# A change to a kernel

A Trainium2 kernel in raw Bass for eight cores. Each change is traced through the code before it is run; then its result is given, and at the end why.

## The inputs

From the reference program:

~~~python
D_MODEL = 1024
BATCH = 32
SEQ = 256
DEPTH = 1
DEC_BATCH = 4
DEC_SEQ = 2048
PAST_LEN = 512
GRID_W = 64
N_HEADS = 8
HEAD_DIM = 64
D_ATT = N_HEADS * HEAD_DIM
N_POOL_GROUPS = 4
POOL_WINDOWS = (2, 4, 8, 16)
D_POOL = 512
POOL_GROUP_DIM = D_POOL // N_POOL_GROUPS
N_BRANCHES = 2
D_IN = D_POOL + 3 * D_ATT + N_BRANCHES * D_MODEL
D_FF = 2816
NA_KH = 8
NA_KW = 16
Q_BLOCK = 128
N_MOD = 9
EPS = 1e-6
NEG = -1e30
kernel_name = "hybrid_pool_natten_macaron_step"
def setup_inputs(seed: int = 0) -> dict:
    key = jax.random.key(seed)
    ks = jax.random.split(key, 32)
    f32 = jnp.float32
    def nrm(k, shape, scale=1.0):
        return jax.random.normal(k, shape, f32) * scale
    def gain(k, shape):
        return 1.0 + 0.1 * jax.random.normal(k, shape, f32)
    D = D_MODEL
    return {
        "x_prompt": nrm(ks[0], (BATCH, SEQ, D)),
        "x_sample": nrm(ks[1], (DEC_BATCH, DEC_SEQ, D)),
        "cache_k": nrm(ks[2], (DEC_BATCH, DEPTH, PAST_LEN, N_HEADS, HEAD_DIM)),
        "cache_v": nrm(ks[3], (DEC_BATCH, DEPTH, PAST_LEN, N_HEADS, HEAD_DIM)),
        "c": nrm(ks[4], (DEC_BATCH, D)),
        "c_ctx": nrm(ks[5], (D,)),
        "w_ada": nrm(ks[6], (DEPTH, D, N_MOD * D), D ** -0.5),
        "b_ada": nrm(ks[7], (DEPTH, N_MOD * D), 0.02),
        "g_ff1": gain(ks[8], (DEPTH, D)),
        "w_ff1_in": nrm(ks[9], (DEPTH, D, 2 * D_FF), D ** -0.5),
        "w_ff1_out": nrm(ks[10], (DEPTH, D_FF, D), D_FF ** -0.5),
        "g_mix": gain(ks[11], (DEPTH, D)),
        "w_in": nrm(ks[12], (DEPTH, D, D_IN), D ** -0.5),
        "q_gain": gain(ks[13], (DEPTH, HEAD_DIM)),
        "k_gain": gain(ks[14], (DEPTH, HEAD_DIM)),
        "w_pool": nrm(ks[15], (DEPTH, N_POOL_GROUPS, POOL_GROUP_DIM, POOL_GROUP_DIM), POOL_GROUP_DIM ** -0.5),
        "pool_scale": gain(ks[16], (DEPTH, D_POOL)),
        "rpb": nrm(ks[17], (DEPTH, N_HEADS, 2 * NA_KH - 1, 2 * NA_KW - 1), 0.1),
        "w_br_pool": nrm(ks[18], (DEPTH, D_POOL, D), D_POOL ** -0.5),
        "w_br_att": nrm(ks[19], (DEPTH, D_ATT, D), D_ATT ** -0.5),
        "w_out": nrm(ks[20], (DEPTH, D, D), D ** -0.5),
        "g_ff2": gain(ks[21], (DEPTH, D)),
        "w_ff2_in": nrm(ks[22], (DEPTH, D, 2 * D_FF), D ** -0.5),
        "w_ff2_out": nrm(ks[23], (DEPTH, D_FF, D), D_FF ** -0.5),
    }
~~~

## The kernel

This version passes the check below. Parts that the changes do not touch are left out, as marked.

~~~python
import contextlib
import numpy as np
import concourse.bass as bass
import concourse.mybir as mybir
from concourse.bass_utils import run_bass_kernel_spmd
F32 = mybir.dt.float32
BF16 = mybir.dt.bfloat16
AF = mybir.ActivationFunctionType
ALU = mybir.AluOpType
D = 1024
DFF = 2816
NJ = DFF // 128
# ... lines 13 to 16 left out
NOWN = NTOK_P + NTOK_S
# ... lines 18 to 25 left out
TT_ALL = [(0, 512, 0), (512, 512, 0), (1024, 512, 1), (1536, 512, 1), (2048, 256, 1)]
# ... lines 27 to 70 left out
class Prog:
# ... lines 72 to 83 left out
    def claim(self, off, nbytes, keys):
        lo, hi = off, off + nbytes
        toks = {}
        keep = []
        for (l, h, rs) in self.regions:
            if l >= hi or h <= lo:
                keep.append((l, h, rs))
                continue
            for r in rs:
                r.dead = True
                for t in ([r.writer] if r.writer is not None else []) + r.readers:
                    if toks.get(t.sem, 0) < t.val:
                        toks[t.sem] = t.val
            if l < lo:
                keep.append((l, lo, rs))
            if h > hi:
                keep.append((hi, h, rs))
        new = []
        for k in keys:
            r = Res()
            r.readers = [Tok(s, v) for s, v in toks.items()]
            self.res[k] = r
            new.append(r)
        keep.append((lo, hi, new))
        self.regions = keep
# ... lines 109 to 119 left out
    def emit(self, eng, fn, reads=(), writes=(), deps=(), inc=True, dma_sem=None):
        toks = [t for t in deps if t is not None]
        for r in list(reads) + list(writes):
            assert not r.dead, "use of a buffer whose memory was given away"
        for r in reads:
            if r.writer is not None:
                toks.append(r.writer)
        for w in writes:
            if w.writer is not None:
                toks.append(w.writer)
            toks.extend(w.readers)
        need = {}
        for t in toks:
            if eng == "pe" and t.sem == "pe":
                continue
            if need.get(t.sem, 0) < t.val:
                need[t.sem] = t.val
        waits = []
        seen = self.seen[eng]
        for s, v in need.items():
            if seen.get(s, 0) >= v:
                continue
            seen[s] = v
            waits.append((s, v))
        if dma_sem is not None:
            self.sem(dma_sem)
            self.cnt[dma_sem] += 16
            tok = Tok(dma_sem, self.cnt[dma_sem])
            incspec = (dma_sem, 16)
        elif inc:
            self.cnt[eng] += 1
            tok = Tok(eng, self.cnt[eng])
            incspec = (eng, 1)
        else:
            tok = Tok(eng, self.cnt[eng] + 1)
            incspec = None
        self.streams[eng].append((waits, fn, incspec))
        for r in reads:
            r.readers.append(tok)
        for w in writes:
            w.writer = tok
            w.readers = []
        return tok
# ... lines 163 to 189 left out
def weave(main, total_main, side, total_side):
    m = s = 0.0
    alive = True
    for cost in main:
        m += cost
        while alive and s * total_main < m * total_side:
            try:
                s += next(side)
            except StopIteration:
                alive = False
    for _ in side:
        pass
def weave_gen(main, total_main, side, total_side):
    m = s = 0.0
    alive = True
    for cost in main:
        m += cost
        yield cost
        while alive and s * total_main < m * total_side:
            try:
                c = next(side)
            except StopIteration:
                alive = False
                break
            s += c
            yield c
    for c in side:
        yield c
# ... lines 218 to 220 left out
class PsumPool:
    def __init__(self, P, banks, name):
        self.P = P
        self.banks = banks
        self.i = 0
        self.name = name
    def next(self):
        b = self.banks[self.i % len(self.banks)]
        self.i += 1
        return b
def build_program():
    nc = bass.Bass("TRN2", target_bir_lowering=False)
    es = contextlib.ExitStack()
    def din(name, shape):
        return nc.dram_tensor(name, list(shape), F32, kind="ExternalInput").ap()
    def dout(name, shape):
        return nc.dram_tensor(name, list(shape), F32, kind="ExternalOutput").ap()
# ... lines 238 to 252 left out
    xs_d = nc.dram_tensor("xspill", [128, 4 * 4096], F32, kind="Internal").ap()
    with es:
        arena_t = es.enter_context(nc.sbuf_tensor("arena", [128, NARENA], F32))
        psum_t = es.enter_context(nc.psum_tensor("ps", [128, 4096], F32))
        P = Prog(nc, es)
        A = Arena(arena_t[:, :], NARENA)
        XT = [A.take(8 * 512 * 4, F32, "p (c t) -> p c t", c=8) for _ in range(4)]
        XN = A.take(8 * NALL * 2, BF16, "p (c t) -> p c t", c=8)
# ... lines 261 to 268 left out
        banks = [P.R("bank", i) for i in range(8)]
        poolA = PsumPool(P, [0, 1, 2, 3], "A")
        poolB = PsumPool(P, [4, 5], "B")
        poolC = PsumPool(P, [6, 7], "C")
# ... lines 273 to 282 left out
        def _wload(u):
            s = u % NSLOT
            src = wts[wsched[u][1], :, :]
            wtok.append(P.emit("pool", lambda e: e.dma_start(out=WR[:, s, :], in_=src),
                               writes=[wslot_res[s]], dma_sem="w%d" % s))
        def _wpump():
            while wstate["next_load"] < len(wsched):
# ... lines 290 to 313 left out
        def plan_ff(which, bi, parts=("ffg", "ffu", "ffd")):
            j0, nj = ff_blocks[bi]
# ... lines 316 to 334 left out
        def plan_win(half, nm):
            for u in range(2):
                plan(("win", half, nm, u), ("win", WCOL[nm] + u))
        def plan_merge(half, jps):
            for jp in jps:
                plan(("g0", half, jp), ("win", 8 + jp))
                plan(("br", half, jp), ("br", jp))
                plan(("g1", half, jp), ("win", 12 + jp))
# ... lines 343 to 352 stand in the diff
        plan_merge(1, [0])
        plan_wo(0)
        plan_merge(1, [1, 2, 3])
        plan_wo(1)
        for bi in range(len(ff_blocks)):
            plan_ff(1, bi)
        def mm(out, lhsT, rhs, start, stop, reads, writes, inc, sgc=False):
            if sgc:
                return P.emit("pe", lambda e: e.matmul(out, lhsT=lhsT, rhs=rhs, start=start, stop=stop,
                                                       skip_group_check=True),
                              reads=reads, writes=writes, inc=inc)
            return P.emit("pe", lambda e: e.matmul(out, lhsT=lhsT, rhs=rhs, start=start, stop=stop),
                          reads=reads, writes=writes, inc=inc)
        def actv(out, in_, func, reads, writes, bias=None, scale=None):
            kw = {}
            if bias is not None:
                kw["bias"] = bias
            if scale is not None:
                kw["scale"] = scale
            return P.emit("act", lambda e: e.activation(out=out, in_=in_, func=func, **kw),
                          reads=reads, writes=writes)
        def vtt(out, in0, in1, op, reads, writes):
            return P.emit("dve", lambda e: e.tensor_tensor(out=out, in0=in0, in1=in1, op=op),
                          reads=reads, writes=writes)
        def vstt(out, in0, scalar, in1, op0, op1, reads, writes):
            return P.emit("dve", lambda e: e.scalar_tensor_tensor(out=out, in0=in0, scalar=scalar, in1=in1,
                                                                   op0=op0, op1=op1),
                          reads=reads, writes=writes)
        def vts(out, in0, s1, op0, reads, writes, s2=None, op1=None):
            if op1 is None:
                return P.emit("dve", lambda e: e.tensor_scalar(out=out, in0=in0, scalar1=s1, scalar2=None, op0=op0),
                              reads=reads, writes=writes)
            return P.emit("dve", lambda e: e.tensor_scalar(out=out, in0=in0, scalar1=s1, scalar2=s2,
                                                            op0=op0, op1=op1), reads=reads, writes=writes)
        def vcopy(out, in_, reads, writes):
            return P.emit("dve", lambda e: e.tensor_copy(out=out, in_=in_), reads=reads, writes=writes)
        def vrecip(out, in_, reads, writes):
            return P.emit("dve", lambda e: e.reciprocal(out=out, in_=in_), reads=reads, writes=writes)
        def vmemset(ap, val, writes):
            return P.emit("dve", lambda e: e.memset(ap, val), writes=writes)
        def sp_dma(out, in_, sem, reads=(), writes=()):
            return P.emit("sp", lambda e: e.dma_start(out=out, in_=in_), reads=reads, writes=writes, dma_sem=sem)
# ... lines 395 to 426 left out
        def load_mix_consts():
            sp_dma(GAINS, gainT[:, :], "gains", writes=[r_gains])
            sp_dma(CST, cst_d[:, :], "const", writes=[r_const])
            P.emit("pool", lambda e: e.dma_start(out=WPOOL, in_=w_pool.rearrange("g c d -> c g d")),
                   writes=[r_wpool], dma_sem="wpool")
            P.emit("pool", lambda e: e.dma_start(out=IDENT, in_=id_d[:, :]), writes=[r_ident], dma_sem="ident")
            vts(QG, GAINS[:, 0:1], 0.125, ALU.mult, [r_gains], [r_mc])
        oX = [0, 16384, 32768, 49152]
        oS = A.off * 4
        oYT = oS + 8192
        oRS = oYT + 8192
        oTB = oRS + 4096
        oF = oTB + 4096
        oXH = oF + 8192
        oG = oXH + 8256
        assert oG + 28672 <= NARENA * 4, (oG + 28672, NARENA * 4)
        def mem(off, nbytes, dtype, pattern=None, **dims):
            assert off % 4 == 0 and nbytes % 4 == 0
            v = arena_t[:, off // 4:(off + nbytes) // 4]
            if dtype == BF16:
                v = v.bitcast(BF16)
            if pattern is not None:
                v = v.rearrange(pattern, **dims)
            return v
        XH = mem(oXH, 8 * NHALO * 4, F32, "p (c t) -> p c t", c=8)
        RS = mem(oRS, 4096, F32, "p (s t) -> p s t", s=2)
        TB = mem(oTB, 4096, F32, "p (s t) -> p s t", s=2)
        HB = mem(oF, 4096, BF16, "p (s j t) -> p s j t", s=2, j=2)
        SIL = mem(oF + 4096, 4096, F32, "p (s t) -> p s t", s=2)
        TMP8 = mem(oG, 16384, F32, "p (s t) -> p s t", s=8)
        def claim_ff():
            P.claim(oF, 4096, [("hb", s, j) for s in range(2) for j in range(2)])
            P.claim(oF + 4096, 4096, [("sil", s) for s in range(2)])
        def claim_x(tt):
            off = oX[tt] if tt < 4 else oXH
            P.claim(off, 16384 if tt < 4 else 8192, [("x", c, tt) for c in range(8)])
        for tt in range(5):
            claim_x(tt)
        claim_ff()
        def claim_rs():
            P.claim(oRS, 4096, [("rs", s) for s in range(2)])
            P.claim(oTB, 4096, [("tb", s) for s in range(2)])
        claim_rs()
        P.claim(oG, 16384, [("tb8", s) for s in range(8)])
        def xview(c, t0, n):
            if t0 < NOWN:
                return XT[t0 // 512][:, c, t0 % 512:t0 % 512 + n]
# ... lines 474 to 478 left out
        def load_x_tile(tt, after=None):
            t0, n, _c = TT_ALL[tt]
            dst = XT[tt] if t0 < NOWN else XH
            src = xin[:, 8 * t0:8 * (t0 + n)].rearrange("p (c t) -> p c t", c=8)
            for c in range(0, 8, 4):
                P.emit("sp", lambda e, c=c: e.dma_start(out=dst[:, c:c + 4, :], in_=src[:, c:c + 4, :]),
                       writes=[rx(cc, t0) for cc in range(c, c + 4)], deps=[after], dma_sem="x%d_%d" % (tt, c))
# ... lines 486 to 490 left out
        def ada_mm(us, acc=None):
            b, blks = acc or (poolC.next(), [])
# ... lines 493 to 520 left out
                         [r_mod, r_gn], [r_der[i]])
            else:
                vts(DER[:, i, :, :], srcv, 0.5, ALU.mult, [r_mod], [r_der[i]])
        def ptt(out, in0, in1, op, reads, writes):
            return P.emit("pool", lambda e: e.tensor_tensor(out=out, in0=in0, in1=in1, op=op),
                          reads=reads, writes=writes)
        def pts(out, in0, s1, reads, writes):
            return P.emit("pool", lambda e: e.tensor_scalar(out=out, in0=in0, scalar1=s1, scalar2=None, op0=ALU.mult),
                          reads=reads, writes=writes)
        norm_cnt = [0]
        def norm_stat(tile):
            t0, n, cond = tile
            b = poolB.next()
            for c in range(8):
                mm(bank_ap(b)[:, 0:n], ONES, XN[:, c, t0:t0 + n], c == 0, c == 7,
                   [rxn(c, t0), r_ones], [banks[b]], inc=(c == 7))
            return b
        def norm_gen(nidx, tile, part="ab", sq="pa", sc="v", mo="a", mid=None, stat=None, gap=0):
            ib = nidx * 3
            ia = nidx * 3 + 1
            t0, n, cond = tile
            if part in ("a", "ab"):
                for c in range(8):
                    eng = sq[c % len(sq)]
                    xv = xview(c, t0, n)
                    dst = XN[:, c, t0:t0 + n]
                    if eng == "p":
                        ptt(dst, xv, xv, ALU.mult, [rx(c, t0)], [rxn(c, t0)])
                    elif eng == "v":
                        vtt(dst, xv, xv, ALU.mult, [rx(c, t0)], [rxn(c, t0)])
                    else:
                        actv(dst, xv, AF.Square, [rx(c, t0)], [rxn(c, t0)])
                    yield 1
            if part == "a":
                return
            for _ in range(gap):
                yield 1
            b = stat if stat is not None else norm_stat(tile)
            s = norm_cnt[0] % 2
            norm_cnt[0] += 1
            rr = P.R("rs", s)
            RS_ = RS[:, s, 0:n]
            for _ in range(gap - 1):
                yield 1
            actv(RS_, bank_ap(b)[:, 0:n], AF.Ln, [banks[b], r_eps], [rr], bias=EPSC, scale=1.0)
            actv(RS_, RS_, AF.Exp, [rr], [rr], scale=-0.5)
            yield 1
            nt = 8 if mid is not None else 2
            TB_ = TMP8 if mid is not None else TB
            tag = "tb8" if mid is not None else "tb"
            def scaled(c):
                f = ptt if sc[c % len(sc)] == "p" else vtt
                f(TB_[:, c % nt, 0:n], xview(c, t0, n), RS_, ALU.mult, [rx(c, t0), rr], [P.R(tag, c % nt)])
            def modulated(c):
                rb = P.R(tag, c % nt)
                if mo[c % len(mo)] == "v":
                    vts(XN[:, c, t0:t0 + n], TB_[:, c % nt, 0:n], DER[:, ia, c, cond:cond + 1], ALU.mult,
                        [rb, r_der[ia], r_der[ib]], [rxn(c, t0)], s2=DER[:, ib, c, cond:cond + 1], op1=ALU.add)
# ... lines 579 to 581 left out
            if mid is not None:
# ... lines 583 to 588 left out
            for c in range(8):
                scaled(c)
                if gap:
# ... lines 592 to 597 left out
            if gap:
                yield 1
                modulated(7)
        def norm_tile(*a, **k):
            run_all(norm_gen(*a, **k))
        silc = [0]
        def ff_GU(G, U, rg, ru, nj, tile, hs, jjs=None):
            t0, n, cond = tile
            for jj in (range(nj) if jjs is None else jjs):
                ba = poolA.next()
                bu = poolA.next()
                for kc in range(8):
                    mm(bank_ap(ba)[:, 0:n], G[:, kc, jj * 128:(jj + 1) * 128], XN[:, kc, t0:t0 + n],
                       kc == 0, kc == 7, [rg, rxn(kc, t0)], [banks[ba]], inc=(kc == 7))
                for kc in range(8):
                    mm(bank_ap(bu)[:, 0:n], U[:, kc, jj * 128:(jj + 1) * 128], XN[:, kc, t0:t0 + n],
                       kc == 0, kc == 7, [ru, rxn(kc, t0)], [banks[bu]], inc=(kc == 7))
                ss = silc[0] % 2
                silc[0] += 1
                actv(SIL[:, ss, 0:n], bank_ap(ba)[:, 0:n], AF.Silu, [banks[ba]], [P.R("sil", ss)])
                vtt(HB[:, hs, jj, 0:n], SIL[:, ss, 0:n], bank_ap(bu)[:, 0:n], ALU.mult,
                    [P.R("sil", ss), banks[bu]], [P.R("hb", hs, jj)])
        def ff_DN(Dn, rd, nj, tile, hs, ig, ms=range(8), chunk_done=None):
            t0, n, cond = tile
            for m in ms:
                by = poolDN.next()
                for jj in range(nj):
                    mm(bank_ap(by)[:, 0:n], Dn[:, jj, m * 128:(m + 1) * 128], HB[:, hs, jj, 0:n],
                       jj == 0, jj == nj - 1, [rd, P.R("hb", hs, jj)], [banks[by]], inc=(jj == nj - 1))
                vstt(xview(m, t0, n), bank_ap(by)[:, 0:n], DER[:, ig, m, cond:cond + 1], xview(m, t0, n),
                     ALU.mult, ALU.add, [banks[by], r_der[ig]], [rx(m, t0)])
                if chunk_done is not None:
                    chunk_done(m, tile)
        poolDN = PsumPool(P, [4, 5, 6, 7], "DN")
        def ff_phase(which, nidx, tiles, after_block=None, tile_done=None, side=(), lazy_load=None,
                     blk0_hook=None, chunk_done=None, first_mod=None):
            ig = nidx * 3 + 2
# ... lines 635 to 641 stand in the diff
                    except StopIteration:
                        side.pop(0)
            if lazy_load is not None:
                _wpump()
                norm_tile(nidx, tiles[0], part="a", sq="va")
                acc = ada_mm(range(0, 4))
                stat0 = norm_stat(tiles[0])
                acc = ada_mm(range(4, 8), acc)
                for ti, u in ((1, 6), (2, 10), (3, 13), (4, 15)):
                    lazy_load(ti, after=wtok[u])
                norm_tile(nidx, tiles[0], part="b", mo="av", stat=stat0, mid=lambda: first_mod(acc))
            nb = len(ff_blocks)
            for bi, (j0, nj) in enumerate(ff_blocks):
                ug, G, rg = wacq(("ffg", which, bi))
                uu, U, ru = wacq(("ffu", which, bi))
                first = bi == 0 and lazy_load is not None
                last = bi == nb - 1
                if not first:
                    ud, Dn, rd = wacq(("ffd", which, bi))
                for step in range(ntt + 1):
                    while side and side[0][0] <= step and not last:
                        pump(1)
                    if step < ntt:
                        ff_GU(G, U, rg, ru, nj, tiles[step], step % 2, jjs=[0])
                        pump(3)
                        if first and step + 1 < ntt:
                            norm_tile(nidx, tiles[step + 1], sq="a" if step == 0 else "pppppppa",
                                      sc="vvvp" if step else "v")
                        if first and step == 1:
                            blk0_hook()
                            ud, Dn, rd = wacq(("ffd", which, bi))
                    for m in range(8):
                        if m == 4 and step < ntt:
                            ff_GU(G, U, rg, ru, nj, tiles[step], step % 2, jjs=range(1, nj))
                            pump(2)
# ... lines 677 to 683 stand in the diff
                    if step >= 1 and last and tile_done is not None:
                        side.append((step - 1, tile_done(step - 1)))
                wrel(ud)
                if after_block is not None:
                    after_block(bi)
            return side
        out_toks = []
        def out_chunk(m, tile):
            t0, n, cond = tile
# ... lines 693 to 718 stand in the diff
        KNF = mem(oG + 8192, 8192, F32, "p (s t) -> p s t", s=4)
        VST = mem(oG + 16384, 8192, F32, "p (s t) -> p s t", s=4)
        PRC = mem(oG + 24576, 4096, BF16, "p (s h t) -> p s h t", s=2, h=2)
        PRW = mem(oG, 10240, BF16, "p (s h t) -> p s h t", s=2, h=2)
# ... lines 723 to 729 stand in the diff
        def rqt(half, hp, tl0, n):
            return [P.R("qt", half, hp, i) for i in range(tl0 // 128, (tl0 + n + 127) // 128)]
        qcnt = {"q": 0, "k": 0}
        def qk_gen(half, nm, dpool, spool, hooks=()):
            hooks = list(hooks)
            is_k = nm == "k"
            tiles = OWN[half] + ([TT_ALL[4]] if (half == 1 and is_k) else [])
            dst = KT[half] if is_k else QT[half]
            gain = KG if is_k else QG
            want_nk = is_k and half == 0
            us = [wacq(("win", half, nm, u)) for u in range(2)]
            pend = []
            def wres(hp, tl0, n):
                return [P.R("kt", half, hp)] if is_k else rqt(half, hp, tl0, n)
            def finish(item):
                b, q, hp, t0, n = item
                b2 = spool.next()
                mm(bank_ap(b2)[:, 0:n], ONESBLK, SQ[:, q % 2, 0:n], True, True, [P.R("sq", q % 2), r_mc], [banks[b2]],
# ... lines 748 to 753 left out
                out = dst[:, hp, tl0:tl0 + n]
                if want_nk:
# ... lines 756 to 760 left out
                    vcopy(out, KNF[:, ks, 0:n], [rk], wres(hp, tl0, n))
                    out_toks.append(sp_dma(nk_d[:, hp, t0:t0 + n], KNF[:, ks, 0:n], "nk%d" % ks, reads=[rk]))
                else:
                    vstt(out, bank_ap(b)[:, 0:n], gain, RSQ[:, s, 0:n], ALU.mult, ALU.mult,
                         [banks[b], rr, r_mc, r_gains], wres(hp, tl0, n))
            for (t0, n, _c) in tiles:
                for u in range(2):
                    W, rw = us[u][1], us[u][2]
                    for bb in range(2):
                        b = dpool.next()
# ... lines 771 to 775 left out
                        actv(SQ[:, q % 2, 0:n], bank_ap(b)[:, 0:n], AF.Square, [banks[b]], [P.R("sq", q % 2)])
# ... lines 777 to 784 left out
            while pend:
# ... lines 786 to 788 left out
        def v_gen(half, dpool):
            us = [wacq(("win", half, "v", u)) for u in range(2)]
            nt = NKV[half] // 128
            P.emit("dve", lambda e: e.memset(VB[half].rearrange("p i h (t e) -> p (i h t) e", t=2)[:, :, 64:66], 1.0),
                   writes=[P.R("vb", half, i) for i in range(nt)])
            for i in range(nt):
                tk = BASE[half] + i * 128
                b = dpool.next()
                for kc in range(8):
                    mm(bank_ap(b), XN[:, kc, tk:tk + 128], us[kc // 4][1][:, kc % 4, :], kc == 0, kc == 7,
                       [us[kc // 4][2], rxn(kc, tk)], [banks[b]], inc=(kc == 7))
                dst = VB[half][:, i, :, :].rearrange("p h (t d) -> p h t d", t=2)[:, :, :, 0:64]
                rv = P.R("vb", half, i)
                if half == 1:
                    vcopy(dst, bank_ap(b).rearrange("p (h t d) -> p h t d", h=4, t=2), [banks[b]], [rv])
                else:
                    sv = i % 4
                    rs = P.R("vst", sv)
                    actv(VST[:, sv, :], bank_ap(b), AF.Copy, [banks[b]], [rs])
                    vcopy(dst, VST[:, sv, :].rearrange("p (h t d) -> p h t d", h=4, t=2), [rs], [rv])
                    out_toks.append(sp_dma(nv_d[tk:tk + 128, :], VST[:, sv, :], "vst%d" % sv, reads=[rs]))
                yield 1.75
            for uu, _W, _r in us:
                wrel(uu)
        def att_scale(acc, nq, s):
            ab = bank_ap(acc)
            rc, ro = P.R("rc", s), P.R("on", s)
            vrecip(RC[:, s, 0:2 * nq], ab[:, 0:132 * nq].rearrange("p (x e) -> p x e", e=66)[:, :, 64], [banks[acc]], [rc])
            for x in range(2 * nq):
                vts(ON[:, s, x * 64:(x + 1) * 64], ab[:, x * 66:x * 66 + 64], RC[:, s, x:x + 1], ALU.mult,
                    [banks[acc], rc], [ro])
        def att_turn(half, hp, c0, acc, nq, s):
            ab = bank_ap(acc)[:, 264:264 + 128 * nq] if nq == 1 else bank_ap(acc)[:, 0:256]
            for x in range(nq):
                mm(ab[:, x * 128:(x + 1) * 128], ON[:, s, x * 128:(x + 1) * 128], IDENT, x == 0, True,
                   [P.R("on", s), r_ident], [banks[acc]], inc=(x == nq - 1), sgc=True)
            vcopy(QT[half][:, hp, c0:c0 + 128 * nq], ab, [banks[acc]], rqt(half, hp, c0, 128 * nq))
        def ctx_att():
            P.claim(oG + 24576, 4096, [("prc", s) for s in range(2)])
            done = []
            n = 0
            def pv(item):
                hp, sq, s = item
                acc = 2 + s
                ab = bank_ap(acc)
                for qt in range(2):
                    for kt in range(2):
                        for h in range(2):
                            x = 2 * qt + h
                            mm(ab[:, x * 66:x * 66 + 65], PRC[:, s, h, kt * 256 + qt * 128:kt * 256 + qt * 128 + 128],
                               VB[0][:, 2 * sq + kt, hp, h * 66:h * 66 + 65], x == 0 and kt == 0, kt == 1,
                               [P.R("vb", 0, 2 * sq + kt), P.R("prc", s)], [banks[acc]],
                               inc=(kt == 1 and x == 3), sgc=True)
                att_scale(acc, 2, s)
            def turn(item):
                hp, sq, s = item
                att_turn(0, hp, sq * 256, 2 + s, 2, s)
            for sq in range(4):
                for hp in range(4):
                    s = n % 2
                    n += 1
                    for kt in range(2):
                        for h in range(2):
                            pr = slice(h * 64, (h + 1) * 64)
                            mm(bank_ap(h)[:, kt * 256:(kt + 1) * 256], KT[0][pr, hp, sq * 256 + kt * 128:sq * 256 + kt * 128 + 128],
                               QT[0][pr, hp, sq * 256:(sq + 1) * 256], True, True,
                               [P.R("kt", 0, hp)] + rqt(0, hp, sq * 256, 256), [banks[h]], inc=(kt == 1), sgc=True)
                    actv(PRC[:, s, :, :], pair_ap(0, 512), AF.Exp, [banks[0], banks[1]], [P.R("prc", s)])
                    yield 1
                    if done:
                        pv(done[-1])
                    if len(done) > 1:
                        turn(done[-2])
                    done.append((hp, sq, s))
                    yield 1
            turn(done[-2])
            pv(done[-1])
            turn(done[-1])
        def lat_att():
            P.claim(oG, 10240, [("prw", s, g) for s in range(2) for g in range(3)])
            for s in range(2):
                P.claim(oG + 10240 + 6144 * s, 6144, [("ebs", s)])
                P.claim(oG + 22528 + 3072 * s, 3072, [("ebx", s)])
            ents = []
            off = 0
            for hp in range(4):
                for b, bs in EBTYPES:
                    w = len(QTILES[b]) * 256
                    ents.append((hp, b, bs, off, w))
# ... lines 878 to 894 left out
            def pv(item, g):
                hp, b, kl, s = item
# ... lines 897 to 899 left out
                for k in range(4 * g, min(4 * g + 4, nk)):
                    Vs, vt, rv = kl[k][3:6]
                    for h in range(2):
                        mm(ab[:, h * 66:h * 66 + 65], PRW[:, s, h, k * 128:(k + 1) * 128],
                           Vs[:, vt, hp, h * 66:h * 66 + 65], k == 0 and h == 0, k == nk - 1,
# ... lines 905 to 907 left out
            def turn(item):
                hp, b, kl, s = item
                att_turn(1, hp, b * 128, 4 + s, 1, s)
            spair = 0
            for e, (hp, tb, bs, _o, w) in enumerate(ents):
                for bi, b in enumerate(bs):
                    s = n % 2
                    n += 1
                    kl = [(KCT, i * 128, P.R("kct"), VC, i, P.R("vc")) for i in range(4)]
                    for (kind, idx, _d) in QTILES[b]:
                        kcol = idx * 128 if kind == "o" else 1024 + idx * 128
                        vt = idx if kind == "o" else 8 + idx
                        kl.append((KT[1], kcol, P.R("kt", 1, hp), VB[1], vt, P.R("vb", 1, vt)))
                    nk = len(kl)
                    for g in range(3):
# ... lines 923 to 925 left out
                        for k in ks:
                            Ks, kcol, rk = kl[k][0:3]
                            for h in range(2):
                                pr = slice(h * 64, (h + 1) * 64)
                                mm(bank_ap(sb + h)[:, (k - 4 * g) * 128:(k - 4 * g + 1) * 128],
                                   Ks[pr, hp, kcol:kcol + 128], QT[1][pr, hp, b * 128:(b + 1) * 128], True, True,
                                   [rk] + rqt(1, hp, b * 128, 128), [banks[sb + h]], inc=(k == ks[-1]), sgc=True)
# ... lines 933 to 947 left out
                    done.append((hp, b, kl, s))
            turn(done[-2])
            for g in range(3):
                pv(done[-1], g)
            turn(done[-1])
        def pool_setup(half):
# ... lines 954 to 962 stand in the diff
            P.claim(oRS, nb, [("pta",)])
            P.claim(o_tb, nb, [("ptb",)])
            for s, o in enumerate(o_dt):
                P.claim(o, 2048, [("dt", s)])
            f = lambda off: mem(off, nb, F32, "p (s l) -> p s l", s=NS)
            return NS, Ls, LP, f(oXH), f(oRS), f(o_tb), [mem(x, 2048, BF16) for x in o_dt]
        def pool_mix(g, DT, s, dpool):
            for ti in range(2):
                b = dpool.next()
                mm(bank_ap(b), WPOOL[:, g, :], DT[:, ti * 512:(ti + 1) * 512], True, True,
                   [r_wpool, P.R("dt", s)], [banks[b]], inc=True)
                actv(YT[:, g, ti * 512:(ti + 1) * 512], bank_ap(b), AF.Identity, [banks[b], r_gains],
                     [P.R("yt", g)], scale=PSC[:, g:g + 1])
                yield 0.25
        def p_gen(half, dpool, keep=None):
# ... lines 978 to 982 left out
            for g in range(4):
# ... lines 984 to 989 left out
                else:
                    h0 = TT_ALL[4][0]
                    b = dpool.next()
# ... lines 993 to 999 left out
                for ti, (t0, n, _c) in enumerate(OWN[half]):
                    b = dpool.next()
# ... lines 1002 to 1004 left out
                    if half == 1:
                        vcopy(pp[:, 0, 8 + ti * 512:8 + (ti + 1) * 512], bank_ap(b), [banks[b]], [rp])
                    else:
                        vcopy(pp[:, 2 * ti:2 * ti + 2, 8:264], bank_ap(b).rearrange("p (s l) -> p s l", s=2),
# ... lines 1009 to 1037 left out
                (lag if keep is None else keep).append((g, DTs[s], s, dpool))
# ... lines 1039 to 1043 left out
        def merge_gen(half, dpool, jps=range(4)):
            if 0 in jps:
                for j in range(8):
                    P.claim(mrg_off[half][j], 2048, [("mrg", half, j)])
            for jp in jps:
# ... lines 1049 to 1051 left out
                for bb in range(2):
                    j = 2 * jp + bb
                    cs = slice(bb * 128, (bb + 1) * 128)
                    for ti, (t0, n, _c) in enumerate(OWN[half]):
                        tl0 = ti * 512
                        s0 = (mcnt["n"] % 2) * 2
                        mcnt["n"] += 1
                        for x, ug in ((0, u0), (1, u1)):
                            rs = P.R("sg", s0 + x)
                            sg = SG[:, s0 + x, :]
                            b = dpool.next()
# ... lines 1063 to 1067 left out
                            b = dpool.next()
                            for kc in range(4):
                                src = YT if x == 0 else QT[half]
                                rr = [P.R("yt", kc)] if x == 0 else rqt(half, kc, tl0, 512)
                                mm(bank_ap(b), u2[1][:, 4 * x + kc, cs], src[:, kc, tl0:tl0 + 512], kc == 0, kc == 3,
# ... lines 1073 to 1080 left out
        def wo_gen(half, dpool):
            us = [wacq(("wo", half, mu)) for mu in range(4)]
            for ti, (t0, n, cond) in enumerate(OWN[half]):
                for m in range(8):
                    uo = us[m // 2]
                    cs = slice((m % 2) * 128, (m % 2) * 128 + 128)
                    b = dpool.next()
                    for j in range(8):
                        mm(bank_ap(b), uo[1][:, j, cs], MRG[half][j][:, ti * 512:(ti + 1) * 512],
                           j == 0, j == 7, [uo[2], P.R("mrg", half, j)], [banks[b]], inc=(j == 7))
                    vstt(xview(m, t0, 512), bank_ap(b), DER[:, 5, m, cond:cond + 1], xview(m, t0, 512),
                         ALU.mult, ALU.add, [banks[b], r_der[5]], [rx(m, t0)])
                    yield 1.75
            for uo in us:
                wrel(uo[0])
        def chain_gens(*gens):
            for g in gens:
# ... lines 1098 to 1129 stand in the diff
            weave(weave_gen(merge_gen(0, d3), 64.0, p_gen(1, d3, keep=kept), 23.0), 108.0, lat_att(), 96.0)
            x_reload(0)
            x_reload(1)
            d4 = PsumPool(P, [0, 1, 2, 3, 6, 7], "d4")
            for g, dt, s, _d in kept:
                run_all(pool_mix(g, dt, s, d4))
# ... lines 1136 to 1140 left out
            weave(merge_gen(1, d4, [1, 2, 3]), 64.0,
                  chain_gens(norm_gen(2, TT_ALL[0], gap=4), norm_gen(2, TT_ALL[1], gap=4)), 52.0)
            wg = wo_gen(1, d4)
            for _ in range(8):
                next(wg)
            n3 = norm_gen(2, TT_ALL[2], sc="vvvp", gap=4)
            weave(wg, 14.0, n3, 20.0)
            return [(3, norm_gen(2, TT_ALL[3], sc="vvvp", gap=4))]
# ... lines 1149 to 1165 left out
            ada_evict(acc)
            derive(0)
            derive(1)
        def ff1_blk0_hook():
            ada_units(list(range(8, 12)))
            derive(2)
# ... lines 1172 to 1178 stand in the diff
        claim_ff()
        ff_phase(1, 2, TT_OWN, chunk_done=out_chunk, side=tail)
        final_waits = {}
        for t in out_toks:
            final_waits[t.sem] = max(final_waits.get(t.sem, 0), t.val)
        assert wstate["next_acq"] == len(wsched), (wstate["next_acq"], len(wsched))
# ... lines 1185 to 1198 left out
        def _(e):
            P.replay("sp", e, final_waits=list(final_waits.items()))
# ... lines 1201 to 1236 left out
def make_in_maps(inp):
# ... lines 1238 to 1288 left out
    for i in range(NCORES):
# ... lines 1290 to 1295 left out
        xin = np.concatenate([xt[:, :, t0:t0 + n].reshape(128, 8 * n) for t0, n, _c in TT_ALL], axis=1)
# ... lines 1297 to 1317 left out
def kernel(**inputs):
    nc = _get_nc()
    maps = make_in_maps(inputs)
    res = run_bass_kernel_spmd(nc, maps, core_ids=list(range(NCORES)))
    B, S = 32, 256
# ... lines 1323 to 1335 left out
~~~

## The check

Each version is built for the chip and then run in the instruction-level simulator with its race detector on. The run must end, and the outputs must be finite and agree with the reference within bounds. A version can fail by a data race, a semaphore race, a deadlock, NaN or inf, wrong values, a read of memory that it has not written, or a refusal by the build. The simulator fills memory that was never written with NaN and refuses most reads of bytes that still belong to an earlier tile. The race detector takes semaphore waits and drains, with what follows from them, as order. Queue order serves between TensorE's matmuls and transposes, except in the row-tile case below; on another engine it does not order a compute instruction's write after an earlier compute instruction's read, whatever the distance. It also counts as data races, when nothing orders them, two engines on one PSUM bank and 32-partition quadrant, reads included; two matmuls from different row tiles of one tiling mode into one bank and quadrant; and two Pool instructions in which different Q7 cores both read or both write the same 16 partitions, the cores being counted from each operand's start partition. A wait on an engine's compute instruction covers its earlier compute instructions. Most reads of SBUF or PSUM bytes last written under another tensor's name are refused, padding included.

## Change 1, to the kernel above

~~~diff
--- before.py
+++ after.py
@@ -343,10 +343,12 @@
         def plan_wo(half):
             for mu in range(4):
                 plan(("wo", half, mu), ("wo", mu))
-        for nm in ("q", "k", "p", "v"):
+        for nm in ("q", "k", "v"):
             plan_win(0, nm)
-        for nm in ("q", "k", "v"):
-            plan_win(1, nm)
+        plan_win(1, "q")
+        plan_win(0, "p")
+        plan_win(1, "k")
+        plan_win(1, "v")
         plan_merge(0, [0])
         plan_win(1, "p")
         plan_merge(0, [1, 2, 3])
@@ -635,7 +637,7 @@
             ntt = len(tiles)
             side = list(side)
             def pump(k):
-                while k > 0 and side:
+                while k > 0 and side and not (lazy_load is not None and side[0][0] > 1):
                     try:
                         next(side[0][1])
                         k -= 1
@@ -677,7 +679,7 @@
                         if step >= 1:
                             ff_DN(Dn, rd, nj, tiles[step - 1], (step - 1) % 2, ig, ms=[m],
                                   chunk_done=chunk_done if last else None)
-                            pump(3 if last else 2)
+                            pump(2)
                     if step == ntt:
                         wrel(ug)
                         wrel(uu)
@@ -693,26 +695,28 @@
             tok = sp_dma(yo[:, m, t0:t0 + n], xview(m, t0, n), "yo%d" % m, reads=[rx(m, t0)])
             out_toks.append(tok)
         def x_spill(tt):
-            P.emit("sp", lambda e: e.dma_start(out=xs_d[:, tt * 4096:(tt + 1) * 4096],
-                                               in_=XT[tt].rearrange("p c t -> p (c t)")),
+            src = XT[tt].rearrange("p c t -> p (c t)")
+            P.emit("sp", lambda e: e.dma_start(out=xs_d[:, tt * 4096:(tt + 1) * 4096], in_=src),
                    reads=[P.R("x", c, tt) for c in range(8)], writes=[P.R("xs", tt)], dma_sem="xs%d" % tt)
         def x_reload(tt):
-            claim_x(tt)
-            P.emit("sp", lambda e: e.dma_start(out=XT[tt].rearrange("p c t -> p (c t)"),
-                                               in_=xs_d[:, tt * 4096:(tt + 1) * 4096]),
+            XT[tt] = XT0[tt ^ 2]
+            dst = XT[tt].rearrange("p c t -> p (c t)")
+            P.claim(oX[tt ^ 2], 16384, [("x", c, tt) for c in range(8)])
+            P.emit("sp", lambda e: e.dma_start(out=dst, in_=xs_d[:, tt * 4096:(tt + 1) * 4096]),
                    reads=[P.R("xs", tt)], writes=[P.R("x", c, tt) for c in range(8)], dma_sem="xr%d" % tt)
+        XT0 = list(XT)
         BASE = (0, 1024)
         OWN = (TT_ALL[0:2], TT_ALL[2:4])
         NKV = (1024, 1280)
-        QT = (mem(oX[2], 8192, BF16, "p (h t) -> p h t", h=4), mem(oS, 8192, BF16, "p (h t) -> p h t", h=4))
-        KT = (mem(oX[2] + 8192, 8192, BF16, "p (h t) -> p h t", h=4),
-              mem(oX[0], 10240, BF16, "p (h t) -> p h t", h=4))
-        VB = (mem(oX[3], 8448, BF16, "p (i h f) -> p i h f", i=8, h=4),
-              mem(oX[1], 10560, BF16, "p (i h f) -> p i h f", i=10, h=4))
-        KCT = mem(oX[1] + 11616, 4096, BF16, "p (h t) -> p h t", h=4)
-        VC = mem(oX[0] + 10240, 4224, BF16, "p (i h f) -> p i h f", i=4, h=4)
-        RC = mem(oX[1] + 10560, 32, F32, "p (s c) -> p s c", s=2)
-        ON = mem(oX[1] + 10592, 1024, BF16, "p (s t) -> p s t", s=2)
+        QT = (mem(oX[0], 8192, BF16, "p (h t) -> p h t", h=4), mem(oS, 8192, BF16, "p (h t) -> p h t", h=4))
+        KT = (mem(oX[0] + 8192, 8192, BF16, "p (h t) -> p h t", h=4),
+              mem(oX[2], 10240, BF16, "p (h t) -> p h t", h=4))
+        VB = (mem(oX[1], 8448, BF16, "p (i h f) -> p i h f", i=8, h=4),
+              mem(oX[3], 10560, BF16, "p (i h f) -> p i h f", i=10, h=4))
+        KCT = mem(oX[3] + 11616, 4096, BF16, "p (h t) -> p h t", h=4)
+        VC = mem(oX[2] + 10240, 4224, BF16, "p (i h f) -> p i h f", i=4, h=4)
+        RC = mem(oX[3] + 10560, 32, F32, "p (s c) -> p s c", s=2)
+        ON = mem(oX[3] + 10592, 1024, BF16, "p (s t) -> p s t", s=2)
         YT = mem(oYT, 8192, BF16, "p (g t) -> p g t", g=4)
         SQ = mem(oG, 2048, BF16, "p (s t) -> p s t", s=2)
         RSQ = mem(oG + 2048, 6144, F32, "p (s t) -> p s t", s=3)
@@ -723,7 +727,7 @@
         EBS = [mem(oG + 10240 + 6144 * s, 6144, F32) for s in range(2)]
         EBX = [mem(oG + 22528 + 3072 * s, 3072, BF16) for s in range(2)]
         SG = mem(oF, 8192, F32, "p (s t) -> p s t", s=4)
-        mrg_off = ([oX[2] + 8192 + 2048 * j for j in range(4)] + [oX[3] + 2048 * j for j in range(4)],
+        mrg_off = ([oX[0] + 8192 + 2048 * j for j in range(4)] + [oX[1] + 2048 * j for j in range(4)],
                    [oG + 2048 * j for j in range(8)])
         MRG = [[mem(o, 2048, BF16) for o in offs] for offs in mrg_off]
         QTILES = qb_tiles()
@@ -954,9 +958,9 @@
             NS, Ls = (4, 256) if half == 0 else (1, 1024)
             LP = Ls + 16
             nb = NS * LP * 4
-            o_tb = oF if half == 0 else oX[3] + 8192
+            o_tb = oF if half == 0 else oX[1] + 8192
             if half == 0:
-                o_dt = [oX[3] + 8448, oX[3] + 10496]
+                o_dt = [oX[1] + 8448, oX[1] + 10496]
             else:
                 o_dt = [oXH + nb, oXH + nb + 2048, o_tb + nb, oRS + nb]
             P.claim(oXH, nb, [("pp",)])
@@ -1098,32 +1102,32 @@
                 for c in g:
                     yield c
         def mixer(left):
-            while left and left[0][0] <= 2:
+            while left and left[0][0] < 2:
                 run_all(left.pop(0)[1])
             side = chain_gens(*[g for _t, g in left])
             P.claim(oYT, 8192, [("yt", g) for g in range(4)])
             P.claim(oS, 8192, [("qt", 1, hp, i) for hp in range(4) for i in range(8)])
-            P.claim(oX[2], 8192, [("qt", 0, hp, i) for hp in range(4) for i in range(8)])
-            P.claim(oX[2] + 8192, 8192, [("kt", 0, hp) for hp in range(4)])
+            P.claim(oX[0], 8192, [("qt", 0, hp, i) for hp in range(4) for i in range(8)])
+            P.claim(oX[0] + 8192, 8192, [("kt", 0, hp) for hp in range(4)])
+            P.claim(oX[1], 8448, [("vb", 0, i) for i in range(8)])
             P.claim(oG, 2048, [("sq", s) for s in range(2)])
             P.claim(oG + 2048, 6144, [("rsq", s) for s in range(3)])
             P.claim(oG + 8192, 8192, [("knf", s) for s in range(4)])
             P.claim(oG + 16384, 8192, [("vst", s) for s in range(4)])
-            d1, s1 = PsumPool(P, [0, 1, 2, 3, 4, 5], "d1"), PsumPool(P, [6, 7], "s1")
-            weave(qk_gen(0, "q", d1, s1), 16.0, side, 40.0)
-            P.claim(oX[3], 8448, [("vb", 0, i) for i in range(8)])
-            P.claim(oX[1] + 11616, 4096, [("kct",)])
-            P.claim(oX[0], 10240, [("kt", 1, hp) for hp in range(4)])
-            P.claim(oX[0] + 10240, 4224, [("vc",)])
-            P.claim(oX[1], 10560, [("vb", 1, i) for i in range(10)])
-            P.claim(oX[1] + 10560, 32, [("rc", s) for s in range(2)])
-            P.claim(oX[1] + 10592, 1024, [("on", s) for s in range(2)])
-            weave(chain_gens(qk_gen(0, "k", d1, s1), v_gen(0, d1)), 30.0, p_gen(0, d1), 21.0)
+            d1, s1 = PsumPool(P, [0, 1, 2, 3], "d1"), PsumPool(P, [6, 7], "s1")
+            weave(chain_gens(qk_gen(0, "q", d1, s1), qk_gen(0, "k", d1, s1), v_gen(0, d1)), 46.0, side, 78.0)
+            P.claim(oX[2], 10240, [("kt", 1, hp) for hp in range(4)])
+            P.claim(oX[2] + 10240, 4224, [("vc",)])
+            P.claim(oX[3], 10560, [("vb", 1, i) for i in range(10)])
+            P.claim(oX[3] + 10560, 32, [("rc", s) for s in range(2)])
+            P.claim(oX[3] + 10592, 1024, [("on", s) for s in range(2)])
+            P.claim(oX[3] + 11616, 4096, [("kct",)])
             P.emit("pool", lambda e: e.dma_start(out=VC.rearrange("p i h f -> p (i h f)"), in_=cv_d[:, :]),
                    writes=[P.R("vc")], dma_sem="vcl")
             P.emit("pool", lambda e: e.dma_start(out=KCT, in_=ck_d[:, :, :]), writes=[P.R("kct")], dma_sem="kcl")
             d2, s2 = PsumPool(P, [4, 5, 6], "d2"), PsumPool(P, [7], "s2")
-            weave(chain_gens(qk_gen(1, "q", d2, s2), qk_gen(1, "k", d2, s2), v_gen(1, d2)), 54.0, ctx_att(), 32.0)
+            weave(weave_gen(chain_gens(qk_gen(1, "q", d2, s2), qk_gen(1, "k", d2, s2), v_gen(1, d2)), 54.0,
+                            p_gen(0, d2), 21.0), 75.0, ctx_att(), 32.0)
             P.claim(oF, 8192, [("sg", s) for s in range(4)])
             d3 = PsumPool(P, [6, 7], "d3")
             kept = []
@@ -1172,7 +1176,9 @@
         def ff1_tile_done(ti):
             if ti < 4:
                 x_spill(ti)
-            return norm_gen(1, TT_ALL[ti], sc="vvvp", gap=4)
+            if ti < 2:
+                return norm_gen(1, TT_ALL[ti], sq="pppa", sc="vvvp", gap=4)
+            return norm_gen(1, TT_ALL[ti], sq="p", sc="vvvp", mo="av", gap=4)
         left = ff_phase(0, 0, TT_ALL, after_block=ff1_after_block, tile_done=ff1_tile_done,
                         lazy_load=load_x_tile, blk0_hook=ff1_blk0_hook, first_mod=first_mod)
         tail = mixer(left)
~~~

### Trace

1. The diff, hunk by hunk.
 - Plan order becomes q0, k0, v0, q1, p0, k1, v1. This touches weight slots and `wacq` order.
 - `pump` in the first FF phase refuses side entries above tile 1.
 - `pump(3 if last else 2)` after each down projection becomes `pump(2)`. This touches the timing of `norm_gen` against `poolDN` banks 4 to 7.
 - Spill and reload bind their APs early, and tile tt returns to region `oX[tt ^ 2]`. QT, KT, VB, KCT, VC, RC and ON trade oX[0],[1] with oX[2],[3].
 - `mrg_off` for half 0, `o_tb` and `o_dt` move likewise.
 - Mixer: only tiles below 2 are flushed first. `d1` shrinks to banks 0 to 3, q0/k0/v0 weave with norms 2 to 4, and p0 joins the second weave on `d2`.
 - `ff1_tile_done` gives tiles 0 and 1 `sq="pppa"`, and the others `sq="p"`, `mo="av"`.

2. Plan order. The first weave acquires q0, k0, v0 in chain order. In `weave_gen`, the first `next` of main acquires q1; then `s * 54 < m * 21` holds with s = 0, so `p_gen(0, d2)` starts before k1. This matches the plan if p_gen acquires at its start; those lines are left out.
 Slot question: can p0 block v1? With q1 at units a and a+1, p0 holds a+2 and a+3, and v1 needs a+6 and a+7. That requires at least 6 slots. The lazy loads index `wtok[15]` after at most 8 ada units have been released, so at least 8 slots exist. Closed.

3. `pump` guard. Could `while side and side[0][0] <= step and not last: pump(1)` spin for ever? In phase 0 `side` starts empty and is filled only under `last`, where that loop is off. In phase 1 `lazy_load` is None. No spin.

4. `pump(2)`: count the side steps. `norm_gen` with gap=4 and no `mid` behaves so:
 - nexts 1 to 8: squares, one yield each;
 - nexts 9 to 12: `for _ in range(gap): yield 1`;
 - next 13: `b = ... norm_stat(tile)`, which writes a bank of `poolB` (4 or 5), then the first of three `gap - 1` yields;
 - nexts 14 and 15: the other two yields;
 - next 16: `actv(RS_, bank_ap(b)..., AF.Ln, ...)` reads that bank.
 Question: does any `ff_DN` emitted between nexts 13 and 16 take the same bank?

5. Bank phase of the down projection. `poolDN` is [4, 5, 6, 7], and each step with step >= 1 calls `ff_DN` for m = 0..7, one `next()` each. Eight is a multiple of four, so on the printed lines m = 0 always takes bank 4. Hence m: 0→4, 1→5, 2→6, 3→7, 4→4, 5→5, 6→6, 7→7.

6. Last block of phase 0. ntt is 5. Tile 0's generator is appended at the end of step 1, by `side.append((step - 1, tile_done(step - 1)))`. Step 2 then runs:
 - `ff_GU(... jjs=[0])`, `pump(3)`: nexts 1, 2, 3;
 - m=0, bank 4, `pump(2)`: 4, 5;
 - m=1, bank 5: 6, 7;
 - m=2, bank 6: 8, 9;
 - m=3, bank 7: 10, 11;
 - m=4: second GU, `pump(2)`: 12, 13. Next 13 emits the statistic matmuls into bank 4 or 5;
 - m=4 down projection into bank 4, `pump(2)`: 14, 15;
 - m=5 down projection into bank 5, `pump(2)`: 16, 17. Next 16 emits Ln.
 Both bank 4 and bank 5 are overwritten between the statistic and its reader. The parity of `poolB` does not matter. The guard lets tile 0 through, since 0 > 1 is false.

7. Compare the old count. With `pump(3)`, step 2 gives 1–3, then 4–6, 7–9, 10–12 after m=0, 1, 2, and 13–15 after m=3. The GU at m=4 is followed by `pump(2)`, so next 16, the Ln, comes before the m=4 projection. No projection stood between write and read, so the old code was clean exactly here. The new count breaks it.

8. Does `emit` prevent the overwrite? It turns tokens into waits in program order. The m=4 or m=5 matmul is emitted as a later writer of `banks[b]`; the statistic has no reader yet, and PE against PE needs no wait. The projection's `vstt` then reads, and Ln later waits for the newest writer. All accesses are ordered, so neither a race nor a bank conflict arises; the wrong contents are simply read. The projection's first matmul has start=True. By the Trainium skill's PSUM page it clears the written-bits and overwrites, so nothing of the statistic remains in the columns used (n = 512 for both).

9. What does Ln see? It sees the last block's down projection for m=4 or m=5: a signed sum of random products, negative in roughly half of 128×512 entries. EPS of 1e-6 does not lift them. Ln of a negative number is NaN, `Exp` with scale −0.5 keeps NaN, and RS multiplies into XN for tile 0. The q, k, v, pool and gate matmuls contract over all chunks, so NaN reaches the nk and nv outputs and, through merge and wo, x itself. The statistic should have been the same positive value on every partition; now both rows and columns are corrupted.

10. Swapped regions. The mixer flushes tiles 0 and 1, then claims oX[0] and oX[1]. Their spills read the old x and are recorded as readers, which `claim` carries over. Norms 2 to 4 still read oX[2], oX[3] and XH; these are claimed only after the first weave has drained `side`. Half 1's `o_dt` at oX[1]+8192+4160 ends at oX[1]+14400, inside 16384. `x_reload(0)` takes oX[2] after `lat_att` has ended, and the `dst` and `src` bindings stop the lambda from seeing a changed `XT`. Closed for the printed reloads; lines 1136 to 1140 are left out.

11. Bank use in the mixer. Norms use 4 and 5, `d1` 0 to 3, `s1` 6 and 7, so a held statistic is not overwritten there. In the second weave `d2` has three banks shared by qk and p_gen. Whether a pending q bank is reused depends on the depth of `pend`, whose lines are left out. This stays open and comes later than step 6 in any case.

12. Engines. The new square choice "p" is a Pool `tensor_tensor` from SBUF x to SBUF XN, and `mo="av"` uses ACT and DVE on SBUF. No Pool operand is in PSUM. Closed.

13. Weighing. The overwritten statistic in step 6 is fixed by emission order and so certain on every schedule. It is ordered, hence no race, and it puts negative numbers through Ln. The possible reuse in `d2` would come later and is uncertain. The forecast is that NaN appears from tile 0's second norm onward.

Verdict before the run: it produces NaN or inf (chance of passing: 4 in 100).

### Result

The version produced NaN or inf.

~~~text
NonfiniteError: dt.float32@ps_set+2560:[[4096, 128], [1, 512]]_acted has 32867 nan elements, 50.15106201171875%
~~~

## Trying a fix

Step 6: +2560 at 512 per bank is bank 5, the sixth poolB draw, for tile 0's statistic; 32867 NaNs are half of m=5's signed projection. Restoring pump(3) in last puts Ln before m=4. Step 11's d2 likely repeats it; s2 has no held bank.

~~~diff
--- before.py
+++ after.py
@@ -680,5 +680,5 @@
                             ff_DN(Dn, rd, nj, tiles[step - 1], (step - 1) % 2, ig, ms=[m],
                                   chunk_done=chunk_done if last else None)
-                            pump(2)
+                            pump(3 if last else 2)
                     if step == ntt:
                         wrel(ug)
@@ -1128,5 +1128,5 @@
             d2, s2 = PsumPool(P, [4, 5, 6], "d2"), PsumPool(P, [7], "s2")
             weave(weave_gen(chain_gens(qk_gen(1, "q", d2, s2), qk_gen(1, "k", d2, s2), v_gen(1, d2)), 54.0,
-                            p_gen(0, d2), 21.0), 75.0, ctx_att(), 32.0)
+                            p_gen(0, s2), 21.0), 75.0, ctx_att(), 32.0)
             P.claim(oF, 8192, [("sg", s) for s in range(4)])
             d3 = PsumPool(P, [6, 7], "d3")
~~~

Tiles 0 and 1 return to the old count: statistic at next 13 and Ln at 16, with no projection between, and the guard stops tile 2. p_gen reads its bank 7 before yielding, so it can share with finish, likely also undivided, while q and k keep three banks alone. The remaining risk is in left-out lines: acquisition order, later reloads and what the NaN hid behind it. The swapped regions look consistent, so passing is likely. Chance of passing: 85 in 100.

The patched version passed the check.

The run confirms that the two hunks together pass; the patched version was not run on a chip. The restored count cures the fault, at the price of the change's `pump(2)` after projections in the last block. The move of `p_gen` to `s2` guesses at left-out lines, as does "p_gen reads its bank 7 before yielding"; no run tested it alone, so a fault in `d2` is not proven.

## Why change 1 failed

The deciding rule is in the code: `emit` orders a write against the accesses emitted before it, and a read against the last writer emitted before it; it does not protect a value still to be read. Before the change, only the pump count kept projections out of that interval for tile 0.

A chip would be harmed too (not run). The Trainium skill's PSUM page says a matmul with `first_mm` overwrites what it writes.

The trace in hindsight. The forecast was right, for the right cause. Steps 4 to 6 decided it, and their counts hold. The result and the printed `poolB` calls point to bank 5, so to m=5.

Step 8 is false in "All accesses are ordered, so neither a race nor a bank conflict arises". The m=5 `vstt` on DVE and Ln on ACT both only read `banks[5]`, and `emit` makes each wait for the writer alone. On the printed lines nothing orders these two reads of one bank. The check counts that as a data race, and the PSUM page calls it a collision when the two reads meet in time. Step 13 repeats the error in "It is ordered, hence no race". The message reports only the NaN. In the patched version Ln is again emitted before the next projection, so both the overwrite and this pair of reads are gone.

Steps 2 and 11 rested on left-out lines. Step 11's doubt about `d2` is not settled: the patched version takes `p_gen` off that pool, and no run tried the restored count with `d2` still shared.

To carry over. When a change alters how often a side generator is pumped between allocations from overlapping PSUM pools, recount the nexts from its bank write to the last read. Then check which allocations of that bank fall between, since waits derived from emission order will not protect the value.
